# A change to a kernel

A Trainium2 kernel in raw Bass. Each change is traced through the code before it is run; then its result is given, and at the end why.

## The inputs

From the reference program:

~~~python
D_MODEL = 1024
BATCH = 1
SEQ = 1024
DEPTH = 1
CHUNK = 64
Q_BLOCK = 128
SB_HEADS = 8
SB_HEAD_DIM = 64
SB_WIDTH = SB_HEADS * SB_HEAD_DIM
HG_HEADS = 4
HG_HEAD_DIM = 128
HG_WIDTH = HG_HEADS * HG_HEAD_DIM
N_BRANCHES = 2
IN_COLS = 3 * SB_WIDTH + 4 * HG_WIDTH + N_BRANCHES * D_MODEL
N_EXPERTS = 64
TOP_K = 8
N_GROUPS = 8
TOPK_GROUPS = 4
EXPERT_DIM = 256
SHARED_DIM = 256
ROUTED_SCALE = 2.5
DISPATCH_BLOCK = 256
N_MOD = 6
EPS = 1e-6
kernel_name = 'chunk_causal_sb_hgrn2_moe_block'
_drawn_inputs = setup_inputs
def setup_inputs(seed: int = 0) -> dict:
    key = jax.random.key(seed)
    ks = jax.random.split(key, 22)
    f32 = jnp.float32
    L, D = DEPTH, D_MODEL
    def nrm(k, shape, scale):
        return jax.random.normal(k, shape, f32) * scale
    return {
        'x': nrm(ks[0], (BATCH, SEQ, D), 1.0),
        'c': nrm(ks[1], (BATCH, D), 1.0),
        'w_ada': nrm(ks[2], (L, D, N_MOD * D), 0.5 * D ** -0.5),
        'b_ada': nrm(ks[3], (L, N_MOD * D), 0.02),
        'norm1_g': 1.0 + nrm(ks[4], (L, D), 0.02),
        'w_in': nrm(ks[5], (L, D, IN_COLS), D ** -0.5),
        'sb_q_norm_g': 1.0 + nrm(ks[6], (L, SB_HEAD_DIM), 0.02),
        'sb_k_norm_g': 1.0 + nrm(ks[7], (L, SB_HEAD_DIM), 0.02),
        'hg_lb_logits': nrm(ks[8], (DEPTH + 1, HG_WIDTH), 0.1),
        'hg_norm_g': 1.0 + nrm(ks[9], (L, HG_HEAD_DIM), 0.02),
        'w_branch_sb': nrm(ks[10], (L, SB_WIDTH, D), SB_WIDTH ** -0.5),
        'w_branch_hg': nrm(ks[11], (L, HG_WIDTH, D), HG_WIDTH ** -0.5),
        'w_out': nrm(ks[12], (L, D, D), D ** -0.5),
        'norm2_g': 1.0 + nrm(ks[13], (L, D), 0.02),
        'w_router': nrm(ks[14], (L, D, N_EXPERTS), D ** -0.5),
        'router_bias': nrm(ks[15], (L, N_EXPERTS), 0.01),
        'w_e_gate': nrm(ks[16], (L, N_EXPERTS, D, EXPERT_DIM), D ** -0.5),
        'w_e_up': nrm(ks[17], (L, N_EXPERTS, D, EXPERT_DIM), D ** -0.5),
        'w_e_down': nrm(ks[18], (L, N_EXPERTS, EXPERT_DIM, D), EXPERT_DIM ** -0.5),
        'w_s_gate': nrm(ks[19], (L, D, SHARED_DIM), D ** -0.5),
        'w_s_up': nrm(ks[20], (L, D, SHARED_DIM), D ** -0.5),
        'w_s_down': nrm(ks[21], (L, SHARED_DIM, D), SHARED_DIM ** -0.5),
    }
def setup_inputs(seed=0):
    import zlib
    import numpy as np
    out = dict(_drawn_inputs(seed))
    spreads = {}
    factors = {'norm1_g': 4.263,
     'sb_q_norm_g': 23.255,
     'sb_k_norm_g': 25.587,
     'hg_lb_logits': 7.787,
     'hg_norm_g': 6.083,
     'norm2_g': 7.397,
     'router_bias': 5.227}
    for name, (base, spread) in spreads.items():
        noise = np.random.default_rng([zlib.crc32(name.encode()), seed]).standard_normal(out[name].shape)
        drawn = base * np.exp(spread * noise) if base else spread * noise
        out[name] = __import__('jax').numpy.asarray(drawn.astype(out[name].dtype))
    for name, factor in factors.items():
        out[name] = (out[name] * factor).astype(out[name].dtype)
    return out
~~~

## The kernel

This version passes the check below. Parts that the changes do not touch are left out, as marked.

~~~python
from contextlib import ExitStack
import concourse.bass as bass
import concourse.mybir as mybir
F32 = mybir.dt.float32
BF16 = mybir.dt.bfloat16
I32 = mybir.dt.int32
U32 = mybir.dt.uint32
ALU = mybir.AluOpType
ACT = mybir.ActivationFunctionType
AX = mybir.AxisListType.X
P = 128
BANK = 512
# ... lines 13 to 16 left out
def build_program(nc, x, c, w_ada, b_ada, norm1_g, w_in, sb_q_norm_g, sb_k_norm_g, hg_lb_logits,
                  hg_norm_g, w_branch_sb, w_branch_hg, w_out, norm2_g, w_router, router_bias,
                  w_e_gate, w_e_up, w_e_down, w_s_gate, w_s_up, w_s_down, out):
    T, D = x.shape[1], x.shape[2]
    KD = D // P
    TT = T // P
    SBW, HGW = w_branch_sb.shape[1], w_branch_hg.shape[1]
    DH = sb_q_norm_g.shape[1]
    HEADS_HG = HGW // P
    PAIRS = SBW // P
    CH = 64
    NCH = T // CH
    NE, _, FE = w_e_gate.shape[1:]
# ... lines 30 to 40 left out
    with ctx:
        def sb(name, shape, dt=F32):
            return ctx.enter_context(nc.sbuf_tensor(name, shape, dt))
        def sem(name):
            return ctx.enter_context(nc.semaphore(name))
        arena = sb("arena", [P, 49152])
        def part(off, *shape):
            n = 1
            for s in shape:
                n *= s
            flat = arena[:, off:off + n]
            if len(shape) == 1:
                return flat
            names = "abcd"[:len(shape)]
            kw = {names[i]: shape[i] for i in range(1, len(shape))}
            return flat.rearrange(f"p ({' '.join(names)}) -> p {' '.join(names)}", **kw)
# ... lines 57 to 63 stand in the diff
        vtok, itok = tok_out["v"], tok_out["i"]
        chunk_w = [part(A_W + 1024 * r, KD, P) for r in range(4)]
        hgb = [{nm: part(A_HG + 6144 * b + 1024 * i, T) for i, nm in
                enumerate(("qs", "ks", "qg", "kl", "ktok", "sg"))} for b in range(2)]
        o_sb, o_hg = part(A_O, PAIRS, T), part(A_O + 4096, HEADS_HG, T)
        states = part(A_O, NCH, P)
        sc_hg = part(A_O + 2048, BANK)
        o_raw = part(A_O + 2560, T)
        a_e = [part(A_HG + 512 * r, BANK) for r in range(2)]
        a_nlk = [part(A_HG + 1024 + 512 * r, BANK) for r in range(4)]
        a_lb = [part(A_HG + 3072 + 512 * r, BANK) for r in range(4)]
        a_p = [part(A_HG + 5120 + 512 * r, BANK) for r in range(4)]
# ... lines 76 to 89 left out
        h2T = part(A_O, KD, T)
# ... lines 91 to 95 left out
        r_sco, r_cho, r_cm, r_mask, r_gate, r_m8, r_sl, r_x = r_
# ... lines 97 to 106 left out
        ident, later, before, ones, blk = (sb(n, [P, P]) for n in ("ident", "later", "before", "ones", "blk"))
        causal = sb("causal", [P, CH])
        scanm = sb("scanm", [P, NCH, CH], BF16)
        tmp = sb("tmp", [P, 2 * T])
        T1, T2 = tmp[:, 0:T], tmp[:, T:2 * T]
        sqx = sb("sqx", [P, BANK])
        sq_t = [part(A_O + 3584, BANK), sqx[:, :]]
        run = [[tmp[:, (2 * hh + b) * BANK:(2 * hh + b + 1) * BANK] for b in range(2)] for hh in range(2)]
        padtab = sqx[:, 0:2 * P].rearrange("p (i c) -> p i c", c=2)
        c_col, sc_col, g1_col = (sb(n, [P, KD]) for n in ("c_col", "sc_col", "g1_col"))
        bcol = sb("bcol", [P, 2, KD])
        sh1, s1 = sb("sh1", [P, KD]), sb("s1", [P, KD])
        gq, gk, gn = (sb(n, [P, 1]) for n in ("gq", "gk", "gn"))
        lbl, lbx = sb("lbl", [P, 2, HEADS_HG]), sb("lbx", [P, 4, HEADS_HG])
        ss, rsq, rst = sb("ss", [P, 2 * TT]), sb("rsq", [P, 2 * TT]), sb("rst", [P, 1])
        eps_c = sb("eps_c", [P, 3])
        decay2 = sb("decay2", [P, 2, NCH])
# ... lines 124 to 131 stand in the diff
        need_i = part(A_O + 512, P).bitcast(I32)
        gat_idx = [part(A_O + 640 + b, 1).bitcast(I32) for b in range(2)]
        sca_idx = [part(A_O + 642 + b, 1).bitcast(I32) for b in range(2)]
        rsm = part(A_HG + 9216, 16, NE)
        pay, rowi = part(A_HG + 9216 + 12 * NE, NE, 2), rsm[:, 14, :].bitcast(U32)
        s8 = rsm[:, 11, :]
        zrow = part(A_HG + 10240, D)
        ps = [ctx.enter_context(nc.psum_tensor(f"ps{b}", [P, BANK], F32)) for b in range(8)]
        h2_d = nc.dram_tensor("h2_rows", (T, D), F32, kind="Internal").ap()
        tab_d = nc.dram_tensor("slot_table", (P * SLOT_TILES, 2), F32, kind="Internal").ap()
        filled = sem("bank_filled")
        act_evac, dve_evac = sem("act_evac"), sem("dve_evac")
        act_chain, dve_chain, pool_chain = sem("act_chain"), sem("dve_chain"), sem("pool_chain")
# ... lines 145 to 151 stand in the diff
        x_sq, xn_ready = sem("x_sq"), sem("xn_ready")
        mod1_ready = sem("mod1_ready")
        row_guess, guess = sem("row_rsqrt_guess"), sem("rsqrt_guess")
# ... lines 155 to 160 left out
        p_ready, p_masked = sem("p_ready"), sem("p_masked")
# ... lines 162 to 168 left out
        h2_out = [sem(f"h2_out{r}") for r in range(2)]
        wr_in, ws_in = sem("wr_in"), sem("ws_in")
# ... lines 171 to 175 left out
        ew_in = [[sem(f"ew_in{b}_{i}") for i in range(3)] for b in range(2)]
# ... lines 177 to 183 left out
        y_ps, y_sb = sem("y_in_psum"), sem("y_in_sbuf")
        y_out = [sem(f"y_out{b}") for b in range(2)]
        jobs, where = [], {}
# ... lines 187 to 231 stand in the diff
            for g in range(2):
                for q, j in enumerate(range(4 * g + 3, -1, -1)):
                    for hh in range(2):
                        steps.append((hp, g, j, hh, q, max(0, P * (j - 4 * g)), j >= 4 * g))
        NS = len(steps)
        turn_last = [m for m, s in enumerate(steps) if s[2] == 0 and s[3] == 1]
        n_diag = [0]
        for s in steps:
            n_diag.append(n_diag[-1] + s[6])
        for m in range(-LAG_S, NS + LAG_O):
            if m + LAG_S < NS:
                job("z", m + LAG_S)
            if 0 <= m < NS:
                job("s", m)
            if m >= LAG_O and m - LAG_O < NS:
                job("o", m - LAG_O)
                hp, g, j, hh, *_ = steps[m - LAG_O]
                if j == 0 and hh == 1:
                    job("a2", 2 * hp + g)
        for dc in range(KD):
# ... lines 252 to 272 stand in the diff
        def emptier(j):
            k = j[0]
            if k == "tr1":
                return "A" if j[1] % 2 else "V"
            if k == "pt":
                return "A" if j[2] % 2 else "V"
            if k == "mg":
                return "A" if j[1] in ("gs", "gh") else "V"
            if k == "o":
                return ""
            return "A" if k in ("pj", "oh", "tr2", "rt", "sg") else "V"
# ... lines 284 to 298 left out
        def wait_emptied(eng, n):
            if emptier(jobs[n]) == "A":
                eng.wait_ge(act_evac, a_count[n + 1])
            else:
                eng.wait_ge(dve_evac, v_count[n + 1])
        def wait_filled(eng, *j):
            eng.wait_ge(filled, where[j] + 1)
# ... lines 306 to 311 left out
        def _(sp):
            def small(dst, src):
                sp.dma_start(dst, src).then_inc(small_in, 16)
            with nc.allow_non_contiguous_dma(reason="small per-channel parameters"):
                small(c_col[:, :], c[0].rearrange("(p k) -> p k", k=KD))
                small(g1_col[:, :], norm1_g[0].rearrange("(p k) -> p k", k=KD))
                small(bcol[:, :, :], b_ada[0, 0:2 * D].rearrange("(m p k) -> p m k", m=2, k=KD))
                for hh in range(2):
                    small(gq[DH * hh:DH * hh + DH, :], sb_q_norm_g[0].rearrange("(p o) -> p o", o=1))
                    small(gk[DH * hh:DH * hh + DH, :], sb_k_norm_g[0].rearrange("(p o) -> p o", o=1))
                small(gn[:, :], hg_norm_g[0].rearrange("(p o) -> p o", o=1))
                for l in range(2):
# ... lines 324 to 332 stand in the diff
            for n, (kind, cc) in enumerate(chunks):
                if n >= 4:
                    wait_filled(sp, "pj", *chunks[n - 4], 1)
                c0 = col[kind] + P * cc
                sp.dma_start(chunk_w[n % 4], w_in_v[:, :, c0:c0 + P]).then_inc(chunk_in[n % 4], 16)
            sp.wait_ge(hg_done, HEADS_HG)
            sp.dma_start(part(A_HG + 8192, 4 * D), b_ada[0:1, 2 * D:6 * D].to_broadcast([P, 4 * D])
                         ).then_inc(bada_in, 16)
            for b in range(8):
                if b == 0:
                    wait_filled(sp, "pj", *chunks[-1], 1)
                else:
                    wait_filled(sp, "a2", b - 1)
                c0 = 2 * D + BANK * b
                sp.dma_start(a2_w, w_ada[0].rearrange("(p k) n -> p k n", k=KD)[:, :, c0:c0 + BANK]
                             ).then_inc(a2_in, 16)
            wait_filled(sp, "o", NS - 1)
            sp.dma_start(wo, w_out[0].rearrange("(k p) n -> p k n", p=P)).then_inc(wo_in, 16)
            wait_filled(sp, "a2", 7)
# ... lines 352 to 357 stand in the diff
                w = mg_w[dc % 2]
                for kind in ("gs", "gh"):
                    c0 = col[kind] + P * dc
                    sp.dma_start(w[kind], w_in_v[:, :, c0:c0 + P]).then_inc(mg_in[dc % 2], 16)
# ... lines 362 to 368 left out
            for src, o in ((w_s_gate, 0), (w_s_up, FE)):
                sp.dma_start(ws_gu[:, :, o:o + FE], src[0].rearrange("(p k) n -> p k n", k=KD)).then_inc(ws_in, 16)
            sp.dma_start(ws_d, w_s_down[0].rearrange("(k p) n -> p k n", p=P)).then_inc(ws_in, 16)
# ... lines 372 to 380 stand in the diff
            e_view = {0: w_e_gate[0].rearrange("e (p k) n -> p e k n", k=KD),
                      1: w_e_up[0].rearrange("e (p k) n -> p e k n", k=KD),
                      2: w_e_down[0].rearrange("e (p k) n -> p e k n", k=2)}
            def load_expert(i, b, gate_up_read=None, down_read=None):
                e = sp.value_load(eid_i[0:1, bass.ds(i, 1)], min_val=0, max_val=NE - 1)
                need = sp.value_load(need_i[0:1, bass.ds(i, 1)], min_val=0, max_val=1)
# ... lines 387 to 409 left out
        def _(pe):
            def mm(o, l, r, start, stop, skip=False):
                return pe.matmul(o, l, r, start=start, stop=stop, skip_group_check=skip)
            pe.wait_ge(const_ready, 1)
            for n, j in enumerate(jobs):
                kind = j[0]
                if slot_of[n] >= RING:
# ... lines 417 to 429 stand in the diff
                    for q in range(4):
                        last = pe.transpose(pb[:, P * q:P * q + P], xt[:, 4 * half + q, k:D:KD], ident[:, :])
                elif kind == "pt":
# ... lines 433 to 438 stand in the diff
                        last = mm(pb[:, :], hT[:, k, P * t:P * t + P], tok_w[which][:, k, :], k == 0, k == KD - 1)
                elif kind == "pj":
                    _, which, cc, half = j
                    ci = chunk_at[which, cc]
                    pe.wait_ge(chunk_in[ci % 4], 16 * (ci // 4 + 1))
                    for k in range(KD):
                        last = mm(pb[:, :], chunk_w[ci % 4][:, k, :], hT[:, k, BANK * half:BANK * (half + 1)],
                                  k == 0, k == KD - 1)
                elif kind == "qn":
                    _, which, cc, half = j
                    wait_emptied(pe, where["pj", which, cc, half])
                    last = mm(pb[:, :], blk[:, :], sq_t[half], True, True)
                elif kind == "ktr":
                    _, h, q4 = j
                    pe.wait_ge(hg_v, 6 * (h + 1))
                    for q in range(4):
                        c0 = P * (4 * q4 + q)
                        last = pe.transpose(pb[:, P * q:P * q + P], hgb[h % 2]["kl"][:, c0:c0 + P], ident[:, :])
                elif kind == "sc":
                    h = j[1]
                    for ch in range(NCH):
                        p0, c0 = CH * (ch % 2), CH * (ch // 2)
                        last = mm(pb[p0:p0 + CH, c0:c0 + CH], hgb[h % 2]["ks"][:, CH * ch:CH * ch + CH],
                                  hgb[h % 2]["qs"][:, CH * ch:CH * ch + CH], True, True)
                elif kind == "kv":
                    _, h, g4 = j
                    if g4 == 0:
                        wait_emptied(pe, where["ktr", h, 1])
                        wait_emptied(pe, where["pt", "i", TT - 1])
                    for q in range(4):
# ... lines 469 to 472 left out
                        last = mm(pb[:, P * q:P * q + P], hgb[h % 2]["ktok"][p0:p0 + CH, P * t:P * t + P],
                                  itok[p0:p0 + CH, t, P * h:P * h + P], True, True)
                elif kind == "oh":
                    _, h, parity = j
                    wait_emptied(pe, where["sc", h])
# ... lines 478 to 498 left out
                elif kind == "s":
# ... lines 500 to 503 left out
                    if q:
                        r0 = c0 + P if diag else 0
                        pe.wait_ge(run_ready, m - 1)
                        last = mm(pb[:, r0:BANK], ones[:, :], run[hh][q % 2][:, r0:BANK], False, True, True)
                elif kind == "o":
                    m = j[1]
                    hp, g, jb, hh, q, c0, diag = steps[m]
# ... lines 511 to 513 left out
                    pe.wait_ge(p_ready, m + 1)
                    if diag:
                        pe.wait_ge(p_masked, n_diag[m + 1])
                    if m == 0:
                        wait_emptied(pe, where["pt", "v", TT - 1])
                        wait_emptied(pe, where["pt", "v", TT - 2])
                    p0, h = DH * hh, 2 * hp + hh
                    last = mm(ps[6 + turn % 2][p0:p0 + DH, c0:BANK], vtok[:, jb, DH * h:DH * h + DH],
                              a_p[m % 4][:, c0:BANK], q == 0, jb == 0, True)
                elif kind == "a2":
# ... lines 524 to 526 left out
                    for k in range(KD):
                        last = mm(pb[:, :], scb[:, k, :], a2_w[:, k, :], k == 0, k == KD - 1)
                elif kind == "mg":
                    _, which, dc, half = j
# ... lines 531 to 535 left out
                    else:
                        src, nk = (o_sb if which == "bs" else o_hg), PAIRS
                        pe.wait_ge(o_evac, 2 * PAIRS)
                    for k in range(nk):
                        last = mm(pb[:, :], w[:, k, :], src[:, k, BANK * half:BANK * half + BANK], k == 0, k == nk - 1)
                elif kind == "out":
                    _, t, half = j
# ... lines 543 to 545 left out
                    for k in range(KD):
                        last = mm(pb[:, :], mT[:, k, P * t:P * t + P], wo[:, k, BANK * half:BANK * half + BANK],
                                  k == 0, k == KD - 1)
                elif kind == "tr2":
                    _, t, kh = j
                    pe.wait_ge(h2_ready, t + 1)
# ... lines 552 to 563 stand in the diff
                    c0 = P * f + (FE if kind == "su" else 0)
                    for k in range(KD):
                        last = mm(pb[:, :], ws_gu[:, k, c0:c0 + P], h2T[:, k, BANK * half:BANK * half + BANK],
                                  k == 0, k == KD - 1)
                elif kind == "pos":
                    pe.wait_ge(mask_ready, 1)
                    for t in range(TT):
                        last = mm(pb[:, NE * t:NE * t + NE], before[:, :], r_mask[:, t, :], True, t == 0)
                        if t:
                            last = mm(pb[:, NE * t:NE * t + NE], ones[:, :], r_pm[:, t, :], False, True)
                elif kind == "cnt":
                    last = mm(pb[:, 0:NE], ones[:, :], r_pm[:, TT, :], True, True)
                elif kind == "eid":
                    pe.wait_ge(eid_ready, 1)
                    last = mm(pb[0:1, 0:P], eidc[:, :], ident[:, :], True, True)
                elif kind == "sd":
                    _, t, half = j
                    wait_emptied(pe, where["su", 1, 1])
                    for f in range(2):
                        last = mm(pb[:, :], a_sh[:, f, P * t:P * t + P], ws_d[:, f, BANK * half:BANK * half + BANK],
                                  f == 0, f == 1)
                last.then_inc(filled, 1)
            def turn_rows(i, b, first=False):
# ... lines 587 to 589 left out
                for kh in range(2):
                    for q in range(4):
                        last = pe.transpose(ps[kh][:, P * q:P * q + P], xg[b][:, 4 * kh + q:D:KD], ident[:, :])
                    last.then_inc(xt_ps, 1)
            def gate_up(i, b):
# ... lines 595 to 597 left out
                for k in range(KD):
                    last = mm(ps[2 + b][:, :], xgT[b][:, k, :], e_gu[b][:, k, :], k == 0, k == KD - 1)
                last.then_inc(gu_ps, 1)
            def turn_act(i, b):
                pe.wait_ge(act_sb, i + 1)
                for k in range(2):
                    last = pe.transpose(ps[4][:, P * k:P * k + P], e_a[b][:, k:FE:2], ident[:, :])
# ... lines 605 to 637 left out
        def _(act):
            chain = [0]
            def step(ins):
                chain[0] += 1
                ins.then_inc(act_chain, 1)
                act.wait_ge(act_chain, chain[0])
            tables = [None]
            def A(out_, in_, func, **kw):
                if func in (ACT.Ln, ACT.Exp):
                    if tables[0] != "ln_exp":
                        act.preload_act_table_set("natural_log_exp_and_others")
                    tables[0] = "ln_exp"
                elif func not in (ACT.Square, ACT.Identity, ACT.Abs):
                    tables[0] = func
                return act.activation(out_, in_, func, **kw)
# ... lines 653 to 659 left out
            A(sc_col[:, :], c_col[:, :], ACT.Silu).then_inc(silu_c, 1)
            act.wait_ge(lb_diff, 1)
            A(lbx[:, 1:3, :], lbx[:, 1:3, :], ACT.Exp).then_inc(lb_exp, 1)
            for t in range(TT):
                act.wait_ge(x_in[t], 16)
                A(hT[:, t, :], xt[:, t, :], ACT.Square, accum_out=ss[:, t:t + 1]).then_inc(x_sq, 1)
# ... lines 666 to 671 left out
            for n, j in enumerate(jobs):
# ... lines 673 to 677 left out
                if kind == "tr1" and mine:
                    _, k, half = j
                    act.wait_ge(mod1_ready, 1)
                    act.wait_ge(x_sq, TT)
                    A(hT[:, k, BANK * half:BANK * half + BANK], pb[:, :], ACT.Identity, bias=sh1[:, k:k + 1],
                      scale=s1[:, k:k + 1]).then_inc(act_evac, 1)
                elif kind == "pt" and mine:
                    act.copy(tok_out[j[1]][:, j[2], :], pb[:, :]).then_inc(act_evac, 1)
                elif kind == "pj":
                    _, which, cc, half = j
                    hb = hgb[cc % 2]
                    sl = slice(BANK * half, BANK * half + BANK)
# ... lines 690 to 696 stand in the diff
                        A(hb["qs"][:, sl], pb[:, :], ACT.Silu).then_inc(act_evac, 1)
                    elif which == "g":
                        A(hb["sg"][:, sl], pb[:, :], ACT.Silu).then_inc(act_evac, 1)
                        if half == 1:
                            v0 = 6 * cc
                            act.wait_ge(hg_v, v0 + 1)
                            hg_step(A(T1, hb["ks"], ACT.Ln))
                            act.wait_ge(hg_v, v0 + 3)
                            hg_step(A(hb["ks"], T2, ACT.Exp, scale=-1.0))
                            hg_step(A(T1, T2, ACT.Exp))
# ... lines 707 to 709 left out
                    else:
# ... lines 711 to 717 left out
                        act.copy(dst[:, cc, sl], pb[:, :]).then_inc(act_evac, 1)
# ... lines 719 to 725 left out
                elif kind == "oh":
                    _, h, half = j
# ... lines 728 to 731 left out
                    act.copy(o_raw[:, sl], pb[:, :]).then_inc(act_evac, 1)
                elif kind == "z":
                    m = j[1]
                    c0 = steps[m][5]
                    e = a_e[m % 2][:, c0:BANK]
                    act.wait_ge(filled, n + 1)
                    if m == 0:
                        act.wait_ge(hg_done, HEADS_HG)
                    if m >= 2:
                        act.wait_ge(dve_evac, v_count[where["z", m - 2] + 1])
                    step(A(e, pb[:, c0:BANK], ACT.Abs))
                    step(A(e, e, ACT.Exp, scale=-1.0))
                    A(e, e, ACT.Ln, bias=1.0).then_inc(l_ready, 1)
                elif kind == "s":
                    m = j[1]
                    c0 = steps[m][5]
# ... lines 748 to 750 left out
                    A(a_p[m % 4][:, c0:BANK], a_lb[m % 4][:, c0:BANK], ACT.Exp).then_inc(p_ready, 1)
                elif kind == "a2":
                    turn = j[1]
                    if turn == 0:
                        act.wait_ge(hg_done, HEADS_HG)
# ... lines 756 to 758 left out
                elif kind == "mg" and mine:
                    _, which, dc, half = j
# ... lines 761 to 763 left out
                    A(mg_t[u % 2][which == "gh"], pb[:, :], ACT.Sigmoid).then_inc(act_evac, 1)
                elif kind == "out":
                    _, t, half = j
                    if half == 1:
                        act.wait_ge(x2_ready, 2 * t + 2)
                        A(T1, x2[:, t, :], ACT.Square, accum_out=ss[:, TT + t:TT + t + 1]).then_inc(x2_sq, 1)
                        act.wait_ge(x2_sq, t + 1)
                        row_rsqrt(TT + t)
                elif kind == "tr2":
                    _, t, kh = j
# ... lines 774 to 782 stand in the diff
            def silu(i, b, reuse):
                act.wait_ge(gu_ps, i + 1)
                if reuse:
                    act.wait_ge(act_sb, i - 1)
                A(e_s[b], ps[2 + b][:, 0:FE], ACT.Silu).then_inc(silu_sb, 1)
# ... lines 788 to 808 left out
        def _(dve):
            chain = [0]
            def step(ins):
                chain[0] += 1
                ins.then_inc(dve_chain, 1)
                dve.wait_ge(dve_chain, chain[0])
# ... lines 815 to 839 left out
            def hg_elementwise(h):
# ... lines 841 to 843 left out
                for kind in ("f", "q", "g"):
                    wait_emptied(dve, where["pj", kind, h, 1])
# ... lines 846 to 850 left out
                dve.tensor_tensor_scan(b["qg"], scanm[:, :, :].rearrange("p n c -> p (n c)"), T1, 0.0,
                                       ALU.mult, ALU.add).then_inc(hg_v, 1)
# ... lines 853 to 875 left out
            def second_norm(t):
                rs, row = rsq[:, TT + t:TT + t + 1], h2row[t % 2]
                dve.wait_ge(row_guess, TT + t + 1)
                step(refine(rs, ss[:, TT + t:TT + t + 1], D * EPS, rst[:, :]))
                if t >= 2:
                    wait_filled(dve, "tr2", t - 2, 1)
                    dve.wait_ge(h2_out[t % 2], 16 * (t // 2))
                step(dve.scalar_tensor_tensor(row, x2[:, t, :], rs, scale2b, ALU.mult, ALU.mult))
# ... lines 884 to 889 stand in the diff
                step(V(r_cho, r_sco, bc(biasb.unsqueeze(1), [P, TT, NE]), ALU.add))
                fan([dve.max(out=r_m8[:, t, GE * g:GE * g + GE], in_=r_cho[:, t, GE * g:GE * g + GE])
                     for t in range(TT) for g in range(NG)])
                m8 = r_m8.rearrange("p t (g k) -> p t g k", k=8)
                gsc, rank, pen = rsm[:, 0, :], rsm[:, 1, :], rsm[:, 2, :]
                g3 = gsc.rearrange("p (t g) -> p t g", g=NG)
                step(V(g3, m8[:, :, :, 0], m8[:, :, :, 1], ALU.add))
                gi, gj = bc(g3.unsqueeze(3), [P, TT, NG, NG]), bc(g3.unsqueeze(2), [P, TT, NG, NG])
                fan([V(four(r_x), gj, gi, ALU.is_gt), V(four(r_cm), gj, gi, ALU.is_equal)])
                step(V(four(r_cm), four(r_cm), bc(jlt[:, :, :].unsqueeze(1), [P, TT, NG, NG]), ALU.mult))
                step(V(r_x, r_x, r_cm, ALU.add))
                step(dve.tensor_reduce(rank, r_x.rearrange("p t (i j) -> p (t i) j", j=NG), AX, ALU.add))
                step(dve.tensor_scalar(rank, rank, float(TOPG), None, ALU.is_lt))
                step(dve.tensor_scalar(pen, rank, -1.0, 1.0e30, ALU.add, ALU.mult))
                groups = lambda ap: ap.rearrange("p t (g k) -> p (t g) k", k=GE)
                step(V(groups(r_cm), groups(r_cho), bc(rank.unsqueeze(2), [P, TT * NG, GE]), ALU.mult))
                step(V(groups(r_cm), groups(r_cm), bc(pen.unsqueeze(2), [P, TT * NG, GE]), ALU.add))
                v8 = rsm[:, 3, :]
                fan([dve.max(out=v8[:, TOPK * t:TOPK * t + TOPK], in_=r_cm[:, t, :]) for t in range(TT)])
                fan([dve.match_replace(out=r_x[:, t, :], in_to_replace=v8[:, TOPK * t:TOPK * t + TOPK],
                                       in_values=r_cm[:, t, :], imm_value=-2.0e30) for t in range(TT)])
                step(dve.tensor_scalar(r_mask, r_x, -1.5e30, None, ALU.is_lt))
                step(dve.tensor_copy(r_pm[:, 1, :], r_mask[:, 0, :]))
                for t in range(1, TT):
                    ins = V(r_pm[:, t + 1, :], r_pm[:, t, :], r_mask[:, t, :], ALU.add)
                    if t < TT - 1:
                        step(ins)
                    else:
                        ins.then_inc(mask_ready, 1)
                step(V(r_gate, r_mask, r_sco, ALU.mult))
                total = rsm[:, 4, 0:TT]
                step(dve.tensor_reduce(total, r_gate, AX, ALU.add))
                step(dve.reciprocal(total, total))
                step(dve.scalar_tensor_tensor(r_gate, r_gate, SCALE_R, bc(total.unsqueeze(2), [P, TT, NE]),
                                              ALU.mult, ALU.mult))
            def slots(n, pb):
                ni, nf, tend, base = rsm[:, 5, :].bitcast(I32), rsm[:, 6, :], rsm[:, 7, :], rsm[:, 8, :]
                dve.tensor_scalar(ni, pb[:, 0:NE], float(P - 1), None, ALU.add).then_inc(dve_evac, 1)
# ... lines 928 to 932 left out
                dve.tensor_reduce(eidc[:, :], base, AX, ALU.add).then_inc(eid_ready, 1)
# ... lines 934 to 950 left out
                V(rowi.bitcast(I32), lo, si, ALU.bitwise_or).then_inc(pay_ready, 1)
            def expert_table(n, pb):
                dve.tensor_scalar(eid_i[0:1, :], pb[0:1, 0:P], float(NE - 1), None, ALU.min).then_inc(dve_evac, 1)
                wait_emptied(dve, n)
                step(dve.memset(need_i[0:1, 0:2], 1))
                V(need_i[0:1, 2:P], eid_i[0:1, 2:P], eid_i[0:1, 0:P - 2], ALU.not_equal).then_inc(eidtab_ready, 1)
            for n, j in enumerate(jobs):
                kind = j[0]
                mine = emptier(j) == "V"
                pb = bank(n)
# ... lines 961 to 974 stand in the diff
                                      sh1[:, k:k + 1], ALU.mult, ALU.add).then_inc(dve_evac, 1)
                elif kind == "pt" and mine:
                    dve.tensor_copy(tok_out[j[1]][:, j[2], :], pb[:, :]).then_inc(dve_evac, 1)
                elif kind == "pj":
                    if j[1] == "g" and j[3] == 1:
                        hg_elementwise(j[2])
                elif kind == "qn":
                    _, which, cc, half = j
                    src = (qT if which == "sq" else kT)[:, cc, BANK * half:BANK * half + BANK]
                    r = sq_t[half]
                    dve.wait_ge(guess, guess_no[n] + 1)
                    refine(r, pb[:, :], DH * EPS, T2[:, 0:BANK]).then_inc(dve_evac, 1)
                    wait_emptied(dve, n)
                    dve.scalar_tensor_tensor(src, src, (gq if which == "sq" else gk)[:, 0:1], r, ALU.mult, ALU.mult
                                             ).then_inc(qk_ready, 1)
                elif kind == "ktr":
                    _, h, q4 = j
                    dve.tensor_copy(hgb[h % 2]["ktok"][:, BANK * q4:BANK * q4 + BANK], pb[:, :]).then_inc(dve_evac, 1)
                elif kind == "sc":
# ... lines 994 to 997 left out
                    dve.tensor_scalar(sc_hg, pb[:, :], BIG, -BIG, ALU.min, ALU.max).then_inc(dve_evac, 1)
# ... lines 999 to 1002 left out
                elif kind == "kv":
                    _, h, g4 = j
# ... lines 1005 to 1017 left out
                elif kind == "on":
                    _, h, half = j
# ... lines 1020 to 1033 left out
                elif kind == "z":
                    m = j[1]
                    hp, g, jb, hh, q, c0, diag = steps[m]
# ... lines 1037 to 1048 left out
                    dve.scalar_tensor_tensor(lb, pb[:, c0:BANK], 0.0, e, ALU.min, ALU.subtract).then_inc(dve_evac, 1)
                elif kind == "s":
                    m = j[1]
                    c0 = steps[m][5]
                    lb = a_lb[m % 4][:, c0:BANK]
                    wait_emptied(dve, where["z", m])
                    dve.tensor_tensor(lb, lb, pb[:, c0:BANK], ALU.subtract).then_inc(dve_evac, 1)
                elif kind == "a2":
# ... lines 1057 to 1059 left out
                    dve.tensor_tensor(dst, pb[:, :], dst, ALU.add).then_inc(dve_evac, 1)
                elif kind == "mg" and mine:
                    _, which, dc, half = j
                    u = 2 * dc + half
                    t_ = mg_t[u % 2][which == "bh"]
                    wait_emptied(dve, where["mg", "gh" if which == "bh" else "gs", dc, half])
                    dve.tensor_tensor(t_, t_, pb[:, :], ALU.mult).then_inc(dve_evac, 1)
                elif kind == "out":
                    _, t, half = j
                    u = 2 * t + half
                    if u == 0:
                        wait_emptied(dve, where["a2", 7])
                        dve.wait_ge(g2_in, 16)
                        step(dve.scalar_tensor_tensor(scale2b, scale2b, 1.0, g2b, ALU.add, ALU.mult))
                        step(dve.tensor_scalar(scale2b, scale2b, float(D) ** 0.5, None, ALU.mult))
                    if u >= 2:
                        dve.wait_ge(x2_ready, u - 1)
                    dve.tensor_tensor(out_t[u % 2], pb[:, :], gate1b[:, BANK * half:BANK * half + BANK], ALU.mult
                                      ).then_inc(dve_evac, 1)
                    if half == 1 and t >= 1:
                        second_norm(t - 1)
# ... lines 1081 to 1087 stand in the diff
                    wait_emptied(dve, where["sg", f, half])
                    dve.tensor_tensor(a, a, pb[:, :], ALU.mult).then_inc(dve_evac, 1)
                elif kind == "pos":
                    dve.tensor_copy(r_cm, pb[:, :].rearrange("p (t e) -> p t e", e=NE)).then_inc(dve_evac, 1)
                elif kind == "cnt":
                    slots(n, pb)
                elif kind == "eid":
                    expert_table(n, pb)
                elif kind == "sd":
                    _, t, half = j
# ... lines 1098 to 1100 left out
                    dve.tensor_tensor(t_, pb[:, :], gate2b[:, BANK * half:BANK * half + BANK], ALU.mult
                                      ).then_inc(dve_evac, 1)
                    wait_emptied(dve, n)
                    dve.tensor_tensor(xs, xs, t_, ALU.add).then_inc(acc_half, 1)
            dve.wait_ge(tab_in, 16)
            dve.tensor_copy(tabi, tab[:, :, 0]).then_inc(tabi_ready, 1)
# ... lines 1107 to 1141 left out
        def _(pool):
            chain = [0]
            def step(ins):
                chain[0] += 1
                ins.then_inc(pool_chain, 1)
                pool.wait_ge(pool_chain, chain[0])
# ... lines 1148 to 1178 left out
            for n, j in enumerate(jobs):
                kind = j[0]
                if kind == "s":
                    m = j[1]
                    hp, g, jb, hh, q, c0, diag = steps[m]
                    if m == 0:
                        pool.wait_ge(hg_done, HEADS_HG)
# ... lines 1186 to 1197 left out
                    a0 = c0 + P if diag else 0
                    if diag:
                        ins = pool.tensor_copy(nxt[:, c0:a0], nlk[:, c0:a0])
                        if q:
                            step(ins)
                        else:
                            ins.then_inc(run_ready, 1)
# ... lines 1205 to 1214 stand in the diff
                    wait_emptied(pool, n)
                    pool.tensor_tensor(mT[:, dc, BANK * half:BANK * half + BANK], mg_t[u % 2][0], mg_t[u % 2][1],
                                       ALU.add).then_inc(merged, 1)
                elif kind == "out":
                    _, t, half = j
# ... lines 1220 to 1224 left out
                    pool.tensor_tensor(xs, xs, out_t[u % 2], ALU.add).then_inc(x2_ready, 1)
# ... lines 1226 to 1233 left out
            pool.dma_start(tab, tab_d.rearrange("(p i) c -> p i c", p=P)).then_inc(tab_in, 16)
# ... lines 1235 to 1239 left out
            for r in range(2):
                pool.wait_ge(h2_out[r], 16 * (TT // 2))
            nstaged = [0]
            def gather(i, b, col_ap, count):
                pool.tensor_copy(gat_idx[b], col_ap).then_inc(staged, 1)
                pool.wait_ge(staged, count)
# ... lines 1246 to 1279 left out
def kernel(**inputs):
# ... lines 1281 to 1286 left out
    for name in _INS:
        a = _np.ascontiguousarray(inputs[name])
        arrays[f"in_{name}"] = a
        args.append(nc.dram_tensor(f"in_{name}", a.shape, _mybir.dt.from_np(a.dtype), kind="ExternalInput").ap())
    _, t, d = inputs["x"].shape
    args.append(nc.dram_tensor("out_rows", (t + 128, d), _mybir.dt.float32, kind="ExternalOutput").ap())
# ... lines 1293 to 1295 left out
~~~

## The check

Each version is built for the chip and then run in the instruction-level simulator with its race detector on. The run must end, and the outputs must be finite and agree with the reference within bounds. A version can fail by a data race, a semaphore race, a deadlock, NaN or inf, wrong values, a read of memory that it has not written, or a refusal by the build. The simulator fills memory that was never written with NaN and refuses most reads of bytes that still belong to an earlier tile.

## Change 1, to the kernel above

~~~diff
--- before.py
+++ after.py
@@ -57,7 +57,7 @@
         A_HT, A_O, A_QK, A_VI, A_HG, A_W = 0, 8192, 16384, 24576, 32768, 45056
         hT = part(A_HT, KD, T)
         xt = part(A_O, TT, D)
-        ada_w = [part(A_HG, KD, D), part(A_VI, KD, D)]
+        ada_w = [part(A_HG + 4096 * q, KD, BANK) if q < 3 else part(A_VI, KD, BANK) for q in range(4)]
         qT, kT = part(A_QK, PAIRS, T), part(A_QK + 4096, PAIRS, T)
         tok_w = {"i": part(A_QK, KD, BANK), "v": part(A_QK + 4096, KD, BANK)}
         tok_out = {"v": part(A_VI, TT, BANK), "i": part(A_VI + 4096, TT, BANK)}
@@ -124,8 +124,8 @@
         tokid, piota = sb("tokid", [P, TT]), sb("piota", [P, 1])
         jlt = sb("jlt", [P, NG, NG], BF16)
         eidc = sb("eidc", [P, 1])
-        wr = part(A_HG + 8192, KD, NE)
-        biasb = part(A_HG + 8704, NE)
+        biasb = T2[:, 0:NE]
+        wr = T2[:, BANK:BANK + KD * NE].rearrange("p (k n) -> p k n", k=KD)
         tab = part(A_O, P, 2)
         tabi = part(A_O + 256, P).bitcast(I32)
         eid_i = part(A_O + 384, P).bitcast(I32)
@@ -145,7 +145,7 @@
         const_ready = sem("const_ready")
         small_in = sem("small_in")
         x_in = [sem(f"x_in{t}") for t in range(TT)]
-        ada_in = [sem(f"ada_in{m}") for m in range(2)]
+        ada_in = [sem(f"ada_in{q}") for q in range(4)]
         tokw_in = {k: sem(f"tokw_in_{k}") for k in ("i", "v")}
         chunk_in = [sem(f"chunk_in{r}") for r in range(4)]
         silu_c = sem("silu_c")
@@ -187,45 +187,57 @@
         def job(*j):
             where[j] = len(jobs)
             jobs.append(j)
-        for m in range(2):
-            job("ada", m)
+        for q in range(4):
+            job("ada", q)
+        job("cols")
         for half in range(2):
             for k in range(KD):
                 job("tr1", k, half)
-        for kind in ("i", "v"):
-            for t in range(TT):
-                job("pt", kind, t)
-        chunks = []
-        def proj(kind, cc):
-            chunks.append((kind, cc))
-            for half in range(2):
-                job("pj", kind, cc, half)
-                if kind in ("sq", "sk"):
-                    pend.append(("qn", kind, cc, half))
-                    if len(pend) > 1:
-                        job(*pend.pop(0))
-        pend = []
-        def hgmm(h):
+        for t in range(TT):
+            job("pt", "i", t)
+        chunks, pend = [], []
+        def proj(kind, cc, half):
+            if half == 0:
+                chunks.append((kind, cc))
+            job("pj", kind, cc, half)
+            if kind in ("sq", "sk"):
+                pend.append(("qn", kind, cc, half))
+                if len(pend) > 1:
+                    job(*pend.pop(0))
+        spare = [("pt", "v", t) for t in range(TT)] + [(kind, cc, half) for kind in ("sq", "sk")
+                                                       for cc in range(PAIRS) for half in range(2)]
+        def fill(count):
+            for _ in range(count):
+                if spare:
+                    f = spare.pop(0)
+                    if f[0] == "pt":
+                        job(*f)
+                    else:
+                        proj(*f)
+        def hgmm(h, after_kv, after_oh, after_on):
             for q4 in range(2):
                 job("ktr", h, q4)
+            fill(1)
             job("sc", h)
             for g4 in range(4):
                 job("kv", h, g4)
+            fill(after_kv)
             for half in range(2):
                 job("oh", h, half)
+            fill(after_oh)
             for half in range(2):
                 job("on", h, half)
+            fill(after_on)
         for h in range(HEADS_HG):
-            for kind in ("f", "q", "g"):
-                proj(kind, h)
+            for kind in ("f", "q"):
+                for half in range(2):
+                    proj(kind, h, half)
             if h >= 1:
-                hgmm(h - 1)
-        for cc in range(PAIRS):
-            proj("sq", cc)
-        job(*pend.pop(0))
-        hgmm(HEADS_HG - 1)
-        for cc in range(PAIRS):
-            proj("sk", cc)
+                hgmm(h - 1, 2, 1, 1)
+            for half in range(2):
+                proj("g", h, half)
+        fill(3)
+        hgmm(HEADS_HG - 1, 2, 1, len(spare))
         job(*pend.pop(0))
         steps = []
         for hp in range(PAIRS):
@@ -252,21 +264,22 @@
             for half in range(2):
                 for kind in ("gs", "gh", "bs", "bh"):
                     job("mg", kind, dc, half)
-        for t in range(TT + 2):
+        for t in range(TT + 3):
             if t < TT:
                 for half in range(2):
                     job("out", t, half)
-            if t >= 2:
+            if t >= 3:
+                job("rt", t - 3)
+            if 2 <= t < TT + 2:
                 for kh in range(2):
                     job("tr2", t - 2, kh)
-        job("rt")
-        for f in range(2):
-            for half in range(2):
-                job("sg", f, half)
-                job("su", f, half)
-        job("pos")
-        job("cnt")
-        job("eid")
+        shared = [(kind, f, half) for f in range(2) for half in range(2) for kind in ("sg", "su")]
+        for n, j in enumerate(shared):
+            job(*j)
+            if n == 2:
+                job("pos")
+                job("cnt")
+                job("eid")
         for t in range(TT):
             for half in range(2):
                 job("sd", t, half)
@@ -324,9 +337,9 @@
                     small(lbl[:, l, :], hg_lb_logits[l].rearrange("(h p) -> p h", p=P))
             for t in range(TT):
                 sp.dma_start(xt[:, t, :], x[0, P * t:P * t + P, :]).then_inc(x_in[t], 16)
-            for m in range(2):
-                sp.dma_start(ada_w[m], w_ada[0].rearrange("(p k) n -> p k n", k=KD)[:, :, m * D:(m + 1) * D]
-                             ).then_inc(ada_in[m], 16)
+            for q in range(4):
+                sp.dma_start(ada_w[q], w_ada[0].rearrange("(p k) n -> p k n", k=KD)[:, :, q * BANK:(q + 1) * BANK]
+                             ).then_inc(ada_in[q], 16)
             w_in_v = w_in[0].rearrange("(p k) n -> p k n", k=KD)
             for kind in ("i", "v"):
                 sp.dma_start(tok_w[kind], w_in_v[:, :, col[kind]:col[kind] + BANK]).then_inc(tokw_in[kind], 16)
@@ -352,6 +365,8 @@
             sp.dma_start(g2b, norm2_g[0:1, :].to_broadcast([P, D])).then_inc(g2_in, 16)
             sp.wait_ge(p_ready, NS)
             sp.wait_ge(run_ready, NS)
+            sp.dma_start(wr, w_router[0].rearrange("(p k) n -> p k n", k=KD)).then_inc(wr_in, 16)
+            sp.dma_start(biasb, router_bias[0:1, :].to_broadcast([P, NE])).then_inc(wr_in, 16)
             for dc in range(KD):
                 if dc >= 2:
                     wait_filled(sp, "mg", "bh", dc - 2, 1)
@@ -372,9 +387,6 @@
             for t in range(TT):
                 sp.wait_ge(h2_ready, t + 1)
                 sp.dma_start(h2_d[P * t:P * t + P, :], h2row[t % 2]).then_inc(h2_out[t % 2], 16)
-            wait_filled(sp, "out", TT - 1, 1)
-            sp.dma_start(wr, w_router[0].rearrange("(p k) n -> p k n", k=KD)).then_inc(wr_in, 16)
-            sp.dma_start(biasb, router_bias[0:1, :].to_broadcast([P, NE])).then_inc(wr_in, 16)
             sp.wait_ge(zero_ready, 1)
             sp.dma_start(out[T:T + P, :], zrow).then_inc(acc_out, 16)
             sp.wait_ge(eidtab_ready, 1)
@@ -417,13 +429,17 @@
                     wait_emptied(pe, ring_jobs[slot_of[n] - RING])
                 pb = bank(n)
                 if kind == "ada":
-                    m = j[1]
+                    q = j[1]
                     pe.wait_ge(silu_c, 1)
-                    pe.wait_ge(ada_in[m], 16)
-                    for jj in range(KD):
+                    pe.wait_ge(ada_in[q], 16)
+                    for k in range(KD):
+                        last = mm(pb[0:1, :], sc_col[:, k:k + 1], ada_w[q][:, k, :], k == 0, k == KD - 1)
+                elif kind == "cols":
+                    wait_emptied(pe, where["ada", 3])
+                    for m in range(2):
                         for k in range(KD):
-                            last = mm(pb[:, jj:jj + 1], ada_w[m][:, k, jj:D:KD], sc_col[:, k:k + 1],
-                                      k == 0, k == KD - 1)
+                            last = mm(pb[:, KD * m + k:KD * m + k + 1], tmp[0:1, D * m + k:D * (m + 1):KD],
+                                      ones[0:1, 0:1], True, True)
                 elif kind == "tr1":
                     _, k, half = j
                     pe.wait_ge(xn_ready, 4 * half + 4)
@@ -433,6 +449,7 @@
                     _, which, t = j
                     if t == 0:
                         pe.wait_ge(tokw_in[which], 16)
+                    if t == 0 and which == "i":
                         wait_emptied(pe, where["tr1", KD - 1, 1])
                         wait_emptied(pe, where["tr1", KD - 2, 1])
                     for k in range(KD):
@@ -552,12 +569,11 @@
                     for q in range(4):
                         last = pe.transpose(pb[:, P * q:P * q + P], h2row[t % 2][:, 4 * kh + q:D:KD], ident[:, :])
                 elif kind == "rt":
+                    t = j[1]
                     pe.wait_ge(wr_in, 32)
-                    wait_emptied(pe, where["tr2", TT - 1, 1])
-                    for t in range(TT):
-                        for k in range(KD):
-                            last = mm(pb[:, NE * t:NE * t + NE], h2T[:, k, P * t:P * t + P], wr[:, k, :],
-                                      k == 0, k == KD - 1)
+                    wait_emptied(pe, where["tr2", t, 1])
+                    for k in range(KD):
+                        last = mm(pb[:, 0:NE], h2T[:, k, P * t:P * t + P], wr[:, k, :], k == 0, k == KD - 1)
                 elif kind in ("sg", "su"):
                     _, f, half = j
                     pe.wait_ge(ws_in, 48)
@@ -690,7 +706,7 @@
                     if which == "f" and half == 0 and cc >= 2:
                         act.wait_ge(hg_done, cc - 1)
                     if which == "f" and half == 0 and cc < 2:
-                        wait_filled(act, "ada", 1)
+                        wait_filled(act, "ada", 3)
                     if which == "f":
                         A(hb["ks"][:, sl], pb[:, :], ACT.Tanh, scale=0.5).then_inc(act_evac, 1)
                     elif which == "q":
@@ -774,9 +790,7 @@
                     act.copy(h2T[:, 4 * kh:4 * kh + 4, P * t:P * t + P],
                              pb[:, :].rearrange("p (k t) -> p k t", k=4)).then_inc(act_evac, 1)
                 elif kind == "rt":
-                    act.wait_ge(h2_out[0], 16 * (TT // 2))
-                    act.wait_ge(h2_out[1], 16 * (TT // 2))
-                    A(part(A_W, TT * NE), pb[:, :], ACT.Exp, scale=-1.0).then_inc(act_evac, 1)
+                    A(r_sco[:, j[1], :], pb[:, 0:NE], ACT.Exp, scale=-1.0).then_inc(act_evac, 1)
                 elif kind == "sg":
                     _, f, half = j
                     A(a_sh[:, f, BANK * half:BANK * half + BANK], pb[:, :], ACT.Silu).then_inc(act_evac, 1)
@@ -884,6 +898,8 @@
                 V(row, row, shift2b, ALU.add).then_inc(h2_ready, 1)
             def routing(n):
                 wait_emptied(dve, n)
+                for r in range(2):
+                    dve.wait_ge(h2_out[r], 16 * (TT // 2))
                 dve.wait_ge(wr_in, 32)
                 step(dve.tensor_scalar(r_sco, r_sco, 1.0, None, ALU.add))
                 step(dve.reciprocal(r_sco, r_sco))
@@ -961,14 +977,14 @@
                 if mine and kind != "z":
                     dve.wait_ge(filled, n + 1)
                 if kind == "ada":
-                    if j[1] == 0:
-                        dve.tensor_tensor(sh1[:, :], pb[:, 0:KD], bcol[:, 0, :], ALU.add).then_inc(dve_evac, 1)
-                    else:
-                        dve.scalar_tensor_tensor(s1[:, :], pb[:, 0:KD], 1.0, bcol[:, 1, :], ALU.add, ALU.add
-                                                 ).then_inc(dve_evac, 1)
-                        wait_emptied(dve, n)
-                        dve.tensor_tensor(s1[:, :], s1[:, :], g1_col[:, :], ALU.mult).then_inc(mod1_ready, 1)
-                        dve.wait_ge(mod1_ready, 1)
+                    dve.tensor_copy(tmp[0:1, BANK * j[1]:BANK * (j[1] + 1)], pb[0:1, :]).then_inc(dve_evac, 1)
+                elif kind == "cols":
+                    step(dve.tensor_tensor(sh1[:, :], pb[:, 0:KD], bcol[:, 0, :], ALU.add))
+                    dve.scalar_tensor_tensor(s1[:, :], pb[:, KD:2 * KD], 1.0, bcol[:, 1, :], ALU.add, ALU.add
+                                             ).then_inc(dve_evac, 1)
+                    wait_emptied(dve, n)
+                    dve.tensor_tensor(s1[:, :], s1[:, :], g1_col[:, :], ALU.mult).then_inc(mod1_ready, 1)
+                    dve.wait_ge(mod1_ready, 1)
                 elif kind == "tr1" and mine:
                     _, k, half = j
                     dve.tensor_scalar(hT[:, k, BANK * half:BANK * half + BANK], pb[:, :], s1[:, k:k + 1],
@@ -1081,7 +1097,8 @@
                     if half == 1 and t == TT - 1:
                         second_norm(t)
                 elif kind == "rt":
-                    routing(n)
+                    if j[1] == TT - 1:
+                        routing(n)
                 elif kind == "su":
                     _, f, half = j
                     a = a_sh[:, f, BANK * half:BANK * half + BANK]
@@ -1205,10 +1222,11 @@
                     if q:
                         pool.tensor_tensor(nxt[:, a0:BANK], now[:, a0:BANK], nlk[:, a0:BANK], ALU.add
                                            ).then_inc(run_ready, 1)
-                    if diag:
-                        pool.wait_ge(p_ready, m + 1)
-                        d = a_p[m % 4][:, c0:c0 + P]
-                        pool.tensor_tensor(d, d, before[:, :], ALU.mult).then_inc(p_masked, 1)
+                    for mm_ in ([m - 1] if m else []) + ([m] if m == NS - 1 else []):
+                        if steps[mm_][6]:
+                            pool.wait_ge(p_ready, mm_ + 1)
+                            d = a_p[mm_ % 4][:, steps[mm_][5]:steps[mm_][5] + P]
+                            pool.tensor_tensor(d, d, before[:, :], ALU.mult).then_inc(p_masked, 1)
                 elif kind == "mg" and j[1] == "bh":
                     _, which, dc, half = j
                     u = 2 * dc + half
~~~

### Trace

1. Hunks in diff order.
- `ada_w`: four [KD, BANK] buffers, three in A_HG and one in A_VI.
- `biasb`, `wr`: moved from A_HG+8704 and A_HG+8192 into T2.
- `ada_in`: four semaphores.
- Job list: `ada` ×4, new `cols`, `pt v`/`sq`/`sk` spread by `fill` through `hgmm`, `hgmm(h-1)` before the `g` projection.
- `rt` per token tile; `pos`, `cnt`, `eid` placed after the third shared-expert job.
- SP: quarter loads of w_ada; `wr`/`biasb` loads before the `mg` weights.
- PE: `ada` as a row product, `cols`, the `pt` wait, `rt`.
- ACT: `ada` wait index; `rt` writes `r_sco[:, t, :]`, h2_out waits gone.
- DVE: h2_out waits in `routing`; `ada`, `cols`; routing at the last `rt`.
- Pool: `p_masked` multiply delayed by one step.

2. `ada` and `cols`. Each `ada_w` takes 8·512 = 4096 words: 32768, 36864, 40960 (ending at 45056 = A_W) and 24576. Matmul: stationary [128,1], moving [128,512], output one row of one bank, within the 512-column limit. DVE copies row q to `tmp[0:1, 512q:512q+512]`. `cols` waits for `ada` 3's evacuation; `dve_evac` is cumulative, so all four copies have landed. Column p of `tmp[0:1, D*m+k:D*(m+1):KD]` is 1024m+8p+k, which matches `(m p k) -> p m k` of `bcol`. Each of the 16 products has start and stop set. The Trainium skill (PSUM page) says a first matmul clears bits, not data, so earlier columns survive. `ones` is used after `const_ready`. `sh1` is stepped before `mod1_ready`. This is sound.

3. Does an early write land on live `ada_w`? `pt v` evacuation overwrites A_VI, but only after its `filled` count, which follows `ada` 3. The hgb buffers are guarded by `wait_filled(act, "ada", 3)`. Closed.

4. `fill` counts. `spare` holds 8+8+8 = 24. Three `hgmm` calls take 5 each (15), `fill(3)` makes 18, and the last `hgmm` takes 1+2+1 and the remaining 2. `chunks` is appended at half 0. `sq` 3 half 0 comes before `g` 3, and half 1 after it. The load four chunks after `sq` 3 waits on its half 1, which is issued before that later chunk's own matmul. No cycle there. `sk` writes kT over `tok_w["v"]` only after all eight `pt v`, by `filled`. One `qn` remains and is popped at the end.

5. Is `sq_t` shared between a pending `qn` and `on`? A `qn` can now be pending across `oh`, which the old order avoided. The lines of `on` that name its square buffer are left out, so this stays open.

6. `hgmm(h-1)` before `g` h: `ktr` waits `hg_v >= 6*h`, and `hg_elementwise(h-1)` runs at the earlier `pj g h-1 1`. `f` for h=2 waits `hg_done >= 1`, and head 0's `on` is earlier. No deadlock.

7. `wr`, `biasb` in T2: `wr` occupies words 512–1023 of T2 and `biasb` 0–63. The loads follow `p_ready >= NS` and `run_ready >= NS`, so reads and writes of `run` are finished. ACT's square dump uses T1 only. Whether a left-out buffer such as `out_t` or `mg_t` lives in tmp is not printed.

8. `rt`: for t=3, `rt 0` follows `tr2 0` of the previous trip; t=10 issues `rt 7` alone. `wait_emptied(pe, where["tr2", t, 1])` covers both halves because `act_evac` counts in order. `wr_in` reaches 32. The ACT write goes to `r_sco` earlier than before; what sits there during `out` is in left-out lines. DVE's other routing writes wait for both h2_out semaphores.

9. The shared jobs now run `sg00, su00, sg01, pos, cnt, eid, su01, sg10, su10, sg11, su11, sd…`. Does anything at `pos`, `cnt`, `eid` destroy an input of the five later products? Those read `h2T[:, k, BANK * half:BANK * half + BANK]` with `h2T = part(A_O, KD, T)`, so k=0 occupies A_O+0 to A_O+1023 on all 128 partitions. `expert_table` writes `eid_i = part(A_O + 384, P)` and `need_i = part(A_O + 512, P)` on partition 0: `tensor_scalar(eid_i[0:1, :], ...)`, `memset(need_i[0:1, 0:2], 1)`, then `need_i[0:1, 2:P]`. These are words 384–639 of h2T's k=0 row on partition 0. Formerly all sg/su jobs stood before `pos`, so `eid_ready` came after every h2T read.

10. Order between the two. `su01` (half 1) reads k=0 words 512–1023, so it includes `need_i`'s 512–639. `sg10` and `su10` read 0–511, including `eid_i`'s 384–511. PE issues `su01` directly after the `eid` product; its visible wait is `pe.wait_ge(ws_in, 48)`, met long before. A ring wait looks only at an older job's bank, and before reading `su01` none looks at `eidtab_ready` or the evacuation of `eid`. DVE starts its writes on the `filled` count of `eid`, so it has no order after `su01`'s read. The Trainium skill's architecture page says engines run in parallel unless a semaphore stands between them. PE reads and DVE writes the same bytes unordered.

11. Even where DVE wins, `sg10` and later would read integer bit patterns in place of partition 0 values for tokens 384–639. Those overwritten values are wrong too, but the unordered access is met first.

12. The Pool delay: at step m it masks step m-1, and m-1 and m at the last step. `a_p` has four slots, `p_masked` still rises once per diagonal step, and PE's `o` waits `n_diag[m+1]`. `o` trails by `LAG_O`, whose value is left out; PE can stall on `p_masked` only if `s` m+1 is not issued before `o` m. LAG_O of at least 1 closes this, and the loop bounds use it as a lag.

13. Ranking: the h2T words overwritten by `eid_i`/`need_i` while `su01` and `sg10` still read them are certain from printed lines on every schedule. Steps 5, 7 and 8 rest on left-out lines. The forecast is a data race between PE and DVE in SBUF, with wrong values behind it.

Verdict before the run: it fails with a data race (chance of passing: 4 in 100).

### Result

The version failed with a data race.

~~~text
RaceCondition: Single-core race (core 0)
WRITE(arena) without proper synchronization with prior op READ(arena) which is PE instruction #1994, but this WRITE is only synchronized with PE instructions through #1977.
Prior Instruction I-3431 :  PE Matmult wait:S[ws_in]>=48 out=[dt.float32@ps5_set:[[512, 128], [1, 512]]] in=[dt.float32@arena_set+8192:[[49152, 128], [1, 512]], dt.float32@arena_set+33152:[[49152, 128], [1, 128]]] start_tensor_calc=True stop_tensor_calc=False tile_size=(128, 128) tile_position=(0, 0) 
Current Instruction I-7524 : DVE TensorScalarPtr wait:S[bank_filled]>=543 out=[dt.int32@arena_set+8576:[[49152, 1], [1, 128]]] in=[dt.float32@ps2_set:[[512, 1], [1, 128]], 63] op0=AluOpType.min reverse0=False op1=AluOpType.bypass reverse1=False apply_transpose=False is_tensor_scalar_addr=False is_scalar_tensor_tensor=False is_tensor_tensor_scan=False negate_second_output=False  update:S[dve_evac]++1
~~~

## Trying a fix

Steps 9 and 10 found it: I-7524 writes `eid_i`, arena 8576 to 8703, synchronised through #1977; #1994 is `su` 1 0, k=0, reading 8192 to 8703. `eid` must follow every `h2T` read; the `tab` load at 8192 likely needs its own wait, since `cnt` stays early.

~~~diff
--- before.py
+++ after.py
@@ -280,5 +280,5 @@
                 job("pos")
                 job("cnt")
-                job("eid")
+        job("eid")
         for t in range(TT):
             for half in range(2):
@@ -1250,4 +1250,5 @@
                                         in_=pay[:, s, :], in_offset=None).then_inc(scat_out, 16)
             pool.wait_ge(scat_out, 16 * TT * TOPK)
+            wait_filled(pool, "su", 1, 1)
             pool.dma_start(tab, tab_d.rearrange("(p i) c -> p i c", p=P)).then_inc(tab_in, 16)
             pool.wait_ge(tabi_ready, 1)
~~~

`eid` is now filled after `su` 1 1, so DVE's table writes and the expert loads behind `eidtab_ready` follow all reads of `h2T`. The added Pool wait gives the `tab` load the same order, and no shared product visibly waits on Pool, so no cycle arises. `pos` and `cnt` stay early. The risk is another early overwrite in left-out routing or scatter lines; no count changes. A pass is likely. Chance of passing: 85 in 100.

The patched version passed the check.

The run confirms that the patched order passes; it was not run on a chip. The patch cures the fault and gives up `eid`'s early place, while `pos` and `cnt` stay early. "must follow every `h2T` read" holds only while the tables lie in A_O; moving them elsewhere is another place to mend. The Pool wait was not tested alone and rests on left-out scatter lines; `tab` touches half 0 alone.

## Why change 1 failed

Bytes shared with a larger tensor may be written for another use only after the last read that still needs that tensor's values in them. In the original kernel all eight `sg`/`su` jobs stood before `pos`, so the wait on `filled` for `eid` covered every read. The Trainium skill's architecture page agrees: engines run in parallel, and unsynchronised access is a real hazard. A chip could feed integer bits into the shared expert (not run).

The trace in hindsight. Steps 9 and 10 decided it and hold. Step 10 puts `su01` first among the exposed readers, through `need_i`; the message pairs `eid_i` with `su10`, which step 10 had also listed.

The wrong values of step 11 come from the same overlap, so the patched version, which finishes the shared products first, has neither. Its pass also leaves no complaint about the doubts of steps 5, 7, 8 and 12, which rested on left-out lines (`on`, `out_t`, `mg_t`, what `r_sco` shares, LAG_O).

To carry over. When jobs are moved ahead of others to fill an engine, list every buffer that the moved jobs write or let another engine write, including small tables laid over a larger tensor, and check that each remaining reader of those bytes is ordered before the write.
